# A change to a kernel

A Trainium2 kernel in raw Bass. Each change is traced through the code before it is run; then its result is given, and at the end why.

## The inputs

From the reference program:

~~~python
D_MODEL = 1024
BATCH = 1
SEQ = 512
DEPTH = 1
CHUNK = 64
QBLK = 128
MEM_LEN = 256
EPS = 1e-6
POOL_WIDTH = D_MODEL // 4
POOL_GROUPS = 4
POOL_GDIM = POOL_WIDTH // POOL_GROUPS
POOL_WINDOWS = (2, 4, 8, 16)
RWKV_WIDTH = D_MODEL // 4
RWKV_HEAD = 64
RWKV_HEADS = RWKV_WIDTH // RWKV_HEAD
D_DECAY_LORA = 64
D_AAA_LORA = 64
D_GATE_LORA = 128
RWKV_COLS = 3 * RWKV_WIDTH + D_DECAY_LORA + D_AAA_LORA + D_GATE_LORA
RWKV_SPLITS = tuple(int(i) for i in np.cumsum(
    [RWKV_WIDTH, RWKV_WIDTH, RWKV_WIDTH, D_DECAY_LORA, D_AAA_LORA]))
RWKV_GN_EPS = 64e-5
DIFF_WIDTH = D_MODEL // 2
DIFF_HEADS = 4
DIFF_VDIM = DIFF_WIDTH // DIFF_HEADS
DIFF_QK = DIFF_VDIM // 2
DIFF_COLS = 3 * DIFF_WIDTH
P_IN = POOL_WIDTH + RWKV_COLS + DIFF_COLS
XA_HEADS = 4
XA_HEAD = D_MODEL // XA_HEADS
D_FF = 2816
CONV_W = 3
F32 = jnp.float32
SGU_CHUNK = 128
SGU_GROUPS = 4
SGU_GROUP_DIM = 128
SGU_WIDTH = SGU_GROUPS * SGU_GROUP_DIM
N_HEADS = 8
HEAD_DIM = 64
IDX_HEADS = 8
IDX_DIM = 64
def setup_inputs(seed=0):
    out = dict(first_inputs(seed))
    for name, value in second_inputs(seed + 1).items():
        if name != "x":
            out[name + "_2"] = value
    for name, value in third_inputs(seed + 2).items():
        if name != "x":
            out[name + "_3"] = value
    return out
def setup_inputs(seed=0):
    import zlib
    import numpy as np
    out = dict(_drawn_inputs(seed))
    spreads = {}
    factors = {'xa_norm_g': 4.752, 'mem_norm_g': 3.297, 'xa_q_norm': 3.771, 'xa_k_norm': 4.059}
    for name, (base, spread) in spreads.items():
        noise = np.random.default_rng([zlib.crc32(name.encode()), seed]).standard_normal(out[name].shape)
        drawn = base * np.exp(spread * noise) if base else spread * noise
        out[name] = __import__('jax').numpy.asarray(drawn.astype(out[name].dtype))
    for name, factor in factors.items():
        out[name] = (out[name] * factor).astype(out[name].dtype)
    return out
~~~

## The kernel

This version passes the check below. Parts that the changes do not touch are left out, as marked.

~~~python
from contextlib import ExitStack, contextmanager
import math
import numpy as np
import concourse.bass as bass
from concourse import mybir
F32 = mybir.dt.float32
F32R = mybir.dt.float32r
ALU = mybir.AluOpType
ACT = mybir.ActivationFunctionType
AX = mybir.AxisListType.X
P = 128
D = 1024
# ... lines 13 to 22 left out
HD = 64
C3 = 88
NC3 = T3 // C3
# ... lines 26 to 32 left out
TOPK = 128
NEG = -1.0e30
# ... lines 35 to 58 left out
    ident = np.eye(P)
# ... lines 60 to 94 left out
    causal = np.where(i[None, :] <= i[:, None], 0.0, NEG)
    causal88 = np.zeros((P, 2 * C3))
    causal88[:C3, :C3] = np.where(np.arange(C3)[None, :] <= np.arange(C3)[:, None], 0.0, NEG)
    parts = {"c_square": sq, "c_levels_r": lr, "c_levels_g": lg, "c_recip_count": recip_count,
             "c_chunk_keep": chunk_keep, "c_gdn_keep": gdn_keep, "c_dist": dist, "c_cos": cos, "c_sin": sin,
             "c_causal": causal, "c_causal88": causal88}
# ... lines 101 to 135 left out
        at = slice(j * D // of, (j + 1) * D // of)
# ... lines 137 to 143 left out
        at = slice(j * D // of, (j + 1) * D // of)
# ... lines 145 to 148 left out
    def lo_upto(self, eng, n):
        while self.lo_next <= min(n, self.total - 1):
            self.split_lo(eng, self.lo_next)
            self.lo_next += 1
# ... lines 153 to 169 left out
    def __init__(self, K, ctx, steps, rows, shape, norm=None, parts=ROW_PARTS, at=None, split=0):
        self.parts, self.split = parts, split
        self.norm, self.tiles = norm, shape[0] if len(shape) > 1 else 1
        self.nc, self.slabs, self.rows, self.steps, self.n0 = K.nc, K.slabs, rows, steps, K.slabs.n
# ... lines 174 to 217 left out
    def ahead_lo(self, dve, steps):
        for i in steps:
            self.slabs.lo_upto(dve, self.n0 + min(i + 2, self.steps))
            if i + self.parts < self.steps:
                self._rows_lo(dve, i + self.parts)
# ... lines 223 to 229 left out
    nc.tensor.matmul(to, lhsT[0], rhs[0], start=start, stop=False)
    nc.tensor.matmul(to, lhsT[0], rhs[1], start=False, stop=False)
    return nc.tensor.matmul(to, lhsT[1], rhs[0], start=False, stop=stop)
def warm(K, bank, count, cols=512):
    for _ in range(count):
        K.nc.tensor.matmul(K.ps[:, bank, 0:cols], K.ident, K.sq[:, 0:cols], start=True, stop=True)
class Chain:
    def __init__(self, eng, sem):
        self.eng, self.sem, self.n = eng, sem, 0
# ... lines 239 to 242 left out
class Core:
    def __init__(self, nc, ctx, stream, total):
        self.nc, self.ctx = nc, ctx
        self.ps = ctx.enter_context(nc.psum_tensor("ps", [P, 8, 512], F32))
        self.slabs = Slabs(nc, ctx, stream, total)
# ... lines 248 to 251 left out
        self.xn = ctx.enter_context(nc.sbuf_tensor("xn", [P, KT, T3], F32))
        self.eps = ctx.enter_context(nc.sbuf_tensor("eps", [P, 7], F32))
        self.ident, self.ones, self.blk, self.rot, self.upper = (self.sq[:, n * P:(n + 1) * P] for n in range(5))
# ... lines 255 to 259 left out
        self.count, self.in_use, self.cleared = 0, [], []
    def sem(self, name):
        self.count += 1
        self.in_use.append(self.nc.alloc_semaphore(name=f"{name}_{self.count}"))
        return self.in_use[-1]
# ... lines 265 to 272 left out
        self.cleared, self.in_use = self.in_use, []
# ... lines 274 to 279 left out
    def pick(self, h, n, rows=8):
        return self.ident[0:rows, h:h + 1].to_broadcast((rows, n))
    def buf(self, ctx, name, shape, dtype=F32):
        self.count += 1
        return ctx.enter_context(self.nc.sbuf_tensor(f"{name}_{self.count}", shape, dtype))
    def next_at(self):
        return -(-self.nc.sbuf_base // WORD) * WORD
    def over(self, name, shape, at):
        return self.nc.alloc_sbuf_tensor_at(name, shape, F32R, offset=at)
    def at(self, name, shape, at):
        return self.nc.alloc_sbuf_tensor_at(name, shape, F32, offset=at)
# ... lines 291 to 295 left out
    def moving(self, ctx, name, shape, pitch=0, at=OPERAND_AT):
# ... lines 297 to 299 left out
    rows = space[:, 0:math.prod(shape[:-1]) * pitch].rearrange("p (r n) -> p r n", n=pitch)[:, :, 0:shape[-1]]
# ... lines 301 to 328 left out
    def __init__(self, K, ctx, src, dst, gain, cols, arrived=None):
        self.arrived = arrived
        self.K, self.src, self.dst, self.gain, (self.lo, self.hi) = K, src, dst, gain, cols
# ... lines 332 to 340 left out
        K, nc = self.K, self.K.nc
# ... lines 342 to 346 left out
        for rows, a, b in self.lots:
            nc.scalar.activation(self.rstd[0:rows, a:b], K.ps[0:rows, 3 + a:3 + b, 0], ACT.Sqrt, bias=K.eps_col[0:rows, :], scale=1.0 / D).then_inc(self.rooted, 1)
    def tensor(self, pe):
        K, nc = self.K, self.K.nc
# ... lines 351 to 360 left out
        K, nc = self.K, self.K.nc
# ... lines 362 to 377 left out
def norm_stage(K, src, dst, gain, cols, transfers=None):
# ... lines 379 to 396 left out
def residual_norm(K, ctx, gain, cols, arrived=None):
    return Norm(K, ctx, lambda k: K.h[:, k, :], lambda k: K.xn[:, k, :], gain, cols, arrived)
class Group:
    def __init__(self, feed, banks, first, steps, filled, filled_before=0, joint=False):
        self.feed, self.banks, self.first, self.steps, self.filled, self.joint = feed, banks, first, steps, filled, joint
        self.before = filled_before
# ... lines 403 to 435 left out
    def __init__(self, K, ctx, gain, n, scale=None, known=False, arrived=None, src=None, like=None, apart=False, at=OPERAND_AT):
        self.K, self.n, self.arrived, self.bias = K, n, arrived, K.eps_col
# ... lines 438 to 455 left out
        K = self.K
        self.gain, self.split, self.known, self.before = gain, split, known, None
# ... lines 458 to 461 left out
        self.split, self.before = True, before
# ... lines 463 to 472 left out
        self.K.nc.vector.scalar_tensor_tensor(out=self.lo[:, k], in0=self.shaped(self.src(k)), scalar=self.K.vec(self.gain, k),
                                              in1=self.hi[:, k].bitcast(F32), op0=ALU.mult, op1=ALU.subtract).then_inc(self.lo_ready, 1)
# ... lines 475 to 486 left out
        K = self.K
# ... lines 488 to 492 left out
        K = self.K
        act.wait_ge(self.summed, 1)
        for rows, a, b in self.lots:
# ... lines 496 to 498 left out
        for rows, a, b in self.lots:
            self.K.nc.vector.reciprocal(self.rstd[0:rows, a:b], self.rstd[0:rows, a:b]).then_inc(self.inverted, 1)
    def spreads(self, pe):
        K = self.K
# ... lines 503 to 508 left out
        K = self.K
# ... lines 510 to 515 left out
        self.h, self.gains, self.bias = K.h, gains, K.eps_squared
# ... lines 517 to 521 left out
        self.K.nc.vector.scalar_tensor_tensor(out=self.lo[:, k, META:T3], in0=self.h[:, k, 0:S], scalar=self.gains.both[:, k:k + 1],
                                              in1=self.hi[:, k, META:T3].bitcast(F32), op0=ALU.mult, op1=ALU.subtract).then_inc(self.lo_ready, 1)
# ... lines 524 to 549 left out
        self.K, self.ins, self.meta = K, ins, K.xn[:, :, 0:META]
# ... lines 551 to 554 left out
        K, nc = self.K, self.K.nc
# ... lines 556 to 565 left out
        self.K, self.h, self.to, self.rows, self.factor = K, K.h, K.xn, rows, factor
# ... lines 567 to 616 left out
    def __init__(self, K, rows, name, tiles, banks, behind=0, early=False, first=0):
        self.K, self.nc, self.slabs, self.rows, self.tiles, self.count = K, K.nc, K.slabs, rows, tiles, tiles + behind
        self.n = rows.n
        self.n0 = K.slabs.n
        K.slabs.n += self.count
        self.halves = [(0, self.n)] if self.n <= 512 else [(0, self.n // 2), (self.n // 2, self.n)]
        self.cut, self.first = banks, first
# ... lines 624 to 638 left out
    def product(self, pe, i, at=None, beside=None):
        slabs, rows, n = self.slabs, self.rows, self.n0 + i
        at = self.tile(i) if at is None else at
# ... lines 642 to 678 left out
        rows, slabs = self.rows, self.slabs
# ... lines 680 to 700 left out
        rows, slabs = self.rows, self.slabs
# ... lines 702 to 718 left out
    def ahead_lo(self, dve, i):
        self.slabs.lo_upto(dve, self.n0 + min(i + 3, self.count + 1))
class Ffn(Columns):
    def __init__(self, K, ctx, name, rows, ups, downs, parts=None):
# ... lines 723 to 732 left out
    def ahead_lo(self, dve, i):
        self.slabs.lo_upto(dve, self.n0 + min(i + 3, self.count))
    def tensor(self, pe):
        slabs, rows, nc = self.slabs, self.rows, self.nc
# ... lines 737 to 781 left out
    def add_residual(self, dve, cols, then=None):
# ... lines 783 to 808 left out
        self.K, self.then = K, then
# ... lines 810 to 832 left out
        K, feed, then = self.K, self.feed, self.then
# ... lines 834 to 843 left out
        self.K, self.minus_lambda, self.ins = K, minus_lambda, ins
# ... lines 845 to 867 left out
        self.K, self.u, self.y, self.ins, self.w = K, pool_u, y, ins, w
# ... lines 869 to 872 left out
        self.arrived, self.chain = K.sem("pool_arrived"), K.sem("pool_chain")
# ... lines 874 to 899 left out
        K = self.K
# ... lines 901 to 903 left out
        K = self.K
# ... lines 905 to 908 left out
def front_1_stage(K, y, pool_u, z, V, diff_qk, diff_v, dist, minus_lambda, pooled, ins):
    nc = K.nc
    POOL, QK, DV, TILES = 8, 10, 18, 22
# ... lines 912 to 924 left out
        rows = Rows(K, local, "mix_norm_g", S, arrived=K.x_arrived)
        cols = Columns(K, rows, "mix1", TILES, 6)
# ... lines 927 to 1177 left out
        self.K, self.nc, self.groups, self.sets = K, K.nc, groups, sets
# ... lines 1179 to 1182 left out
        at = flat[g * SQUARE:(g + 1) * SQUARE, n * self.per * self.unit + g * SQUARE:]
# ... lines 1184 to 1189 left out
        nc, rows = self.nc, self.groups * SQUARE
# ... lines 1191 to 1210 left out
        nc, rows = self.nc, self.groups * SQUARE
# ... lines 1212 to 1222 left out
def rwkv_chunk_stage(K, V, tok, out, ins):
    nc = K.nc
    (_, a_t, b_t, k_t, r_t, _, _) = V
    (a_tok, v_tok) = tok
    (x1, x2, rbk) = out
    rb, rk = rbk[0:CH], rbk[CH:P]
    PAIRS, LOTS = 2, 4
# ... lines 1230 to 1241 left out
        arrived, zeroed, b_zeroed, a_zeroed, unit_set, chain, a_ready, b_ready, r_ready, placed, ak_masked, rb_masked, w_filled, w_out, zh_filled, turned_h, zh_out, invh_out, dh_filled, low_out, low_ready, x_filled = (K.sem(f"rwkv_{n}") for n in (
            "masks_arrived", "blocks_zeroed", "b_zeroed", "A_zeroed", "unit_set", "chunk_chain", "a_blocks_ready", "b_blocks_ready", "r_blocks_ready",
            "inverses_placed", "ak_masked", "rb_masked", "w_filled", "w_out", "zh_filled", "turned_h", "zh_out", "invh_out", "dh_filled", "low_out", "low_ready", "x_filled"))
# ... lines 1245 to 1500 left out
def rwkv_scan_stage(K, V, tok, mats, y, memory):
# ... lines 1502 to 1505 left out
    PAIRS = 2
    with ExitStack() as local:
# ... lines 1508 to 1512 left out
        u_filled, u_ready, s_filled, s_ready, y_filled, y_out, chain, cleared = (K.sem(n) for n in (
# ... lines 1514 to 1667 left out
def head_norm_stage(K, groups, beside, jobs, tile_rows, tile_count):
# ... lines 1669 to 1679 left out
    with ExitStack() as local:
# ... lines 1681 to 1700 left out
        def take(e, n):
            src, place, t0, k = lots[n]
# ... lines 1703 to 1711 left out
        with K.stage() as block:
            @block.tensor
            def _(pe):
# ... lines 1715 to 1734 left out
                def spreads(n):
# ... lines 1736 to 1741 left out
                    for i, (a, b) in enumerate(token_tiles(n)):
                        if heads == 1:
                            value = rstd[0:b - a, n, i:i + 1].to_broadcast((b - a, P))
                        else:
                            value = pair[0:b - a, n % 2, i].rearrange("p h r -> p (h r)")
# ... lines 1747 to 1761 left out
            def _(act):
                for at in range(0, firsts[G], 2):
                    nc.scalar.activation(square[:, at, 0:sources[at].shape[-1]], sources[at], ACT.Square).then_inc(squared, 1)
                def roots(n):
                    _, _, width, times = groups[n]
                    act.wait_ge(summed, n + 1)
                    for rows, a, b in shares(n):
                        nc.scalar.activation(rstd[0:rows, n, a:b], sums_at(n, rows, a, b), ACT.Sqrt, bias=K.eps_times[times][0:rows, :], scale=times / width).then_inc(rooted, 1)
# ... lines 1770 to 1789 left out
            def _(dve):
# ... lines 1791 to 1808 left out
                for n in range(G + 2):
                    if n < G:
                        inverses(n)
                    if n >= 2:
                        applications(n - 2)
# ... lines 1814 to 1820 stand in the diff
    kmax = units[0][2]
    value_rows = value_rows or rows
    flat = K.ps[:].rearrange("p b n -> p (b n)")
    dts = (width + P - 1) // P
    drows = P if paired else min(width, P)
# ... lines 1826 to 1832 left out
    with ExitStack() as local:
        p = K.buf(local, "probs", [P, KEEP, parts, kmax * rows])
        s = K.buf(local, "scores", [P, 2, parts, kmax * rows]) if bias else None
# ... lines 1836 to 1841 stand in the diff
            lo = (u % 2) * 1024 + part * 512
            return flat[0:rows, lo:lo + n]
        def stream(sp):
            if woven:
                woven.sync(sp)
# ... lines 1847 to 1849 left out
        with K.stage() as block:
# ... lines 1851 to 1854 left out
            def _(pe):
                def score(u):
                    keys = units[u][2] * rows
                    if u >= 2:
                        pe.wait_ge(exped if bias is None else maxed, parts * (u - 1))
# ... lines 1860 to 1889 left out
                def values(u):
# ... lines 1891 to 1894 left out
                    for d in range(dts):
                        for t in range(kt):
                            last = nc.tensor.matmul(K.ps[0:drows, 6 + u % 2, d * rows:(d + 1) * rows], value(h, t, d), pT[0:value_rows, u % depth, t, :], start=t == 0, stop=t == kt - 1)
# ... lines 1898 to 1903 stand in the diff
                        woven.tensor(pe, n)
            @block.vector
            def _(dve):
                link = Chain(dve, chain)
                def maxima(u):
                    keys = units[u][2] * rows
# ... lines 1910 to 1949 left out
            def _(act):
# ... lines 1951 to 1959 left out
                def turned_out(u):
                    kt = units[u][2]
                    act.wait_ge(turned, u + 1)
                    if u >= depth:
                        act.wait_ge(o_filled, (u - depth) // 2 + 1 if paired else u - 1)
# ... lines 1965 to 1968 left out
                def out_pair(u):
                    m = u // 2
                    if u % 2:
                        act.wait_ge(o_filled, m + 1)
                        nc.scalar.activation(place(units[u], 0), K.ps[0:P, 6 + m % 2, 0:rows], ACT.Copy).then_inc(o_out, 1)
                def out(u):
                    act.wait_ge(o_filled, u + 1)
# ... lines 1976 to 1981 stand in the diff
                    turn(n, EXP, exps)
                    turn(n, TURN_OUT, turned_out)
                    turn(n, OUT, out_pair if paired else out)
                    if woven:
                        woven.scalar(act, n)
            @block.gpsimd
# ... lines 1988 to 1993 stand in the diff
                    pp = p[0:rows, u % KEEP]
                    inv = stat[0:rows, u % KEEP, 0, 3:4]
                    if parts == 1:
                        nc.gpsimd.tensor_scalar(pp[:, 0, 0:keys], pp[:, 0, 0:keys], inv, None, ALU.mult).then_inc(p_ready, 1)
                    else:
                        nc.gpsimd.tensor_scalar(factors[0:rows, u % KEEP, :], K.ident[0:rows, 0:rows], inv, None, ALU.mult).then_inc(spread, 1)
def mixer_1(K, y, ins):
    nc = K.nc
    with ExitStack() as mix:
        z = K.buf(mix, "rwkv_z", [P, 8, 1 + S])
        with ExitStack() as rec:
# ... lines 2005 to 2008 left out
            with ExitStack() as early:
# ... lines 2010 to 2012 left out
                minus_lambda = K.buf(early, "minus_lambda", [P, 1])
# ... lines 2014 to 2016 left out
                with ExitStack() as att:
                    biases = K.buf(att, "diff_bias", [P, 4, S])
                    units = [(h, i, i + 1) for h in range(4) for i in range(4)]
# ... lines 2020 to 2022 left out
                    def scores(unit, part, lo, hi, to):
# ... lines 2024 to 2026 left out
                    attention_stage(K, units, P, scores, lambda h, t, d: diff_v[:, t, h * P:(h + 1) * P],
                                    lambda unit, d: y[:, 4 + unit[0], unit[1] * P:(unit[1] + 1) * P],
                                    bias=lambda unit: biases[:, unit[0], (3 - unit[1]) * P:4 * P],
# ... lines 2030 to 2049 left out
def cross_front_stage(K, rows, q, k, y):
    nc = K.nc
    TILES = KT
    LANES = {2: [("k", 0)], 3: [("k", 1)], 4: [("q", 0)], 5: [("q", 1), ("k", 2)], 6: [("q", 2), ("k", 3)], 7: [("q", 3)]}
    line = [lane for i in sorted(LANES) for lane in LANES[i]]
    place = {lane: n for n, lane in enumerate(line)}
    with ExitStack() as local:
# ... lines 2057 to 2063 left out
        def width(lane):
# ... lines 2065 to 2067 left out
        with K.stage() as block:
# ... lines 2069 to 2096 left out
            def _(act):
# ... lines 2098 to 2104 left out
                def square_root(lane):
# ... lines 2106 to 2110 left out
                    nc.scalar.activation(root[:, n % 2, 0:width(lane)], K.ps[:, 6 + n % 2, 0:width(lane)], ACT.Sqrt,
                                         bias=K.eps_times[times], scale=times / (4 * HD)).then_inc(rooted, 1)
# ... lines 2113 to 2147 left out
def cross_attention(K, rows, o, k, v, ins):
    nc = K.nc
    with ExitStack() as xa:
        q = K.buf(xa, "xa_q", [P, KT, S])
        cross_front_stage(K, rows, q, k, o)
        def scores(unit, part, lo, hi, to):
# ... lines 2154 to 2160 left out
def conv_ffn_1(K, rows, y, then):
    nc = K.nc
    with ExitStack() as local:
# ... lines 2164 to 2170 left out
        conv, gelu, chain, multiplied = (K.sem(n) for n in ("conv_done", "gelu_done", "conv_chain", "ffn_multiplied"))
# ... lines 2172 to 2284 left out
def front_2_stage(K, sgu, rows, u, vg, q, v, k, k_odd, qi, ki, wi, scores, spare, ins):
# ... lines 2286 to 2300 left out
    place = {lane: n for n, lane in enumerate(line)}
    table, part, relu = spare[:, 0:2, :], spare[:, 2:4, :], spare[:, 4:6, :]
    wide_w = spare[:, 6, :]
    with ExitStack() as local:
        cols = Columns(K, rows, "front2", SLABS, 6)
        causal = K.buf(local, "causal", [P, P])
# ... lines 2307 to 2505 left out
def gates_select_stage(K, rows, gate, scores, mask, spare, ins):
    nc = K.nc
    TILES, ROUNDS, SHORT = 16, TOPK // 8, 6
    above, equal, work = spare[:, 0, :], spare[:, 1, :], spare[:, 2, :]
    with ExitStack() as local:
        cols = Columns(K, rows, "gates2", TILES, 8)
        causal = K.buf(local, "causal", [P, P])
# ... lines 2513 to 2516 left out
        arrived, chain = K.sem("causal_arrived"), K.sem("select_chain")
        with K.stage() as block:
            @block.sync
            def _(sp):
                sp.dma_start(causal[:], ins["c_causal"]).then_inc(arrived, 16)
                cols.sync(sp)
            @block.tensor
            def _(pe):
                for i in range(TILES):
                    if i >= cols.turns:
                        pe.wait_ge(drained, i - cols.turns + 1)
                    cols.product(pe, i)
            @block.gpsimd
# ... lines 2530 to 2536 stand in the diff
                for i in range(TILES):
                    cols.ahead_hi(act, i)
# ... lines 2539 to 2570 left out
class WovenMerge:
    BANKS, FIRST, SLABS, KS = (1, 3), 4, 4, 4
    def __init__(self, K, room, x, gate, merged):
        self.K, self.x, self.gate, self.merged = K, x, gate, merged
        self.n0 = K.slabs.n
        K.slabs.n += self.SLABS
        self.hi, self.lo = room.hi[:, 0:self.KS], room.lo[:, 0:self.KS]
        self.hi_ready, self.lo_ready, self.filled, self.drained = (
# ... lines 2579 to 2584 stand in the diff
        if not 0 <= m < KT:
            return
        slab, odd = self.n0 + m // 2, m % 2
# ... lines 2588 to 2612 left out
    def vector(self, dve, n):
        if n < self.KS:
            dve.wait_ge(self.hi_ready, n + 1)
            self.K.nc.vector.tensor_tensor(self.lo[:, n], self.x[:, n, :], self.hi[:, n].bitcast(F32), ALU.subtract).then_inc(self.lo_ready, 1)
# ... lines 2617 to 2661 left out
class Network2:
    TILES = FF2 // P
# ... lines 2664 to 2710 left out
    def gpsimd(self, pool):
        self.ffn.rows.add(pool)
def block_2_mixer(K, rows, y, ins):
    with ExitStack() as mix:
# ... lines 2715 to 2720 left out
        with ExitStack() as att:
            mask = K.buf(att, "dsa_mask", [P, 4, S])
            with ExitStack() as front:
                vg = K.buf(front, "sgu_v", [P, 4, S])
                ki = K.buf(front, "index_k", [P, 2, S])
                scores = {i: K.buf(front, "index_score", [P, (i + 1) * P]) for i in range(1, 4)}
# ... lines 2727 to 2734 left out
            attention_stage(K, [(h, i, i + 1) for h in range(8) for i in range(4)], P, part_scores,
                            lambda h, t, d: v[:, t, h * HD:(h + 1) * HD],
                            lambda unit, d: yb[:, unit[0] // 2, unit[1] * P:(unit[1] + 1) * P],
                            bias=lambda unit: mask[:, unit[1], 0:unit[2] * P], paired=True, depth=3,
                            woven=WovenMerge(K, rows, u, gate, lambda m: K.xn[:, m, 0:S]))
        merge_stage(K, yb, gate, lambda m: K.xn[:, m, 0:S])
FOX_HEADS = 8
GDN_HEADS = 8
QUAD = 4
# ... lines 2744 to 2801 left out
def mix_in_3_stage(K, network, fq, fk, fv, gin, wide_heads, causal, scale, factor, ins):
    nc = K.nc
    TILES, GDN, FV, FQ, FK = 25, 1, 13, 17, 21
# ... lines 2805 to 2808 left out
    with ExitStack() as local:
# ... lines 2810 to 2817 left out
        cleared = K.sem("heads_cleared")
# ... lines 2819 to 3021 left out
def gate_3_stage(K, rows, yf, yg, gates, merge_rows):
    nc = K.nc
    Z, TILES = 4, 20
# ... lines 3025 to 3115 left out
def gdn_rates_stage(K, wide_heads, q, q0, tok, last_decay, k_wide, zeroed, keys, values, rooms, ins):
    nc = K.nc
    heads = wide_heads[0:8]
    k_tok = k_wide[0:C3]
# ... lines 3120 to 3122 left out
    with ExitStack() as local:
        turned, turned_out, spread, chain, q_filled, q_out, last_in, picked, cleared, tiles_turned, tiles_out = (K.sem(n) for n in (
# ... lines 3125 to 3132 left out
        with K.stage() as block:
# ... lines 3134 to 3138 left out
            def _(pe):
# ... lines 3140 to 3158 left out
                for n in range(SPREADS):
# ... lines 3160 to 3162 left out
                    nc.tensor.matmul(K.ps[:, 2 + n % 2, 0:hi - lo], pair[:, i, :], wide_heads[:, 3, lo:hi], start=True, stop=True).then_inc(q_filled, 1)
# ... lines 3164 to 3167 left out
            def _(dve):
                link = Chain(dve, chain)
                nc.vector.tensor_copy(last_sum[:], wide_heads[:, 2, :].rearrange("h (c i) -> h c i", i=C3)[:, :, C3 - 1]).then_inc(last_in, 1)
# ... lines 3171 to 3176 left out
                nc.vector.tensor_tensor(tok[:, 3], sums, tok[:, 1], ALU.subtract).then_inc(turned_out, 1)
                for n in range(SPREADS):
                    i, (lo, hi) = n // 2, HALVES[n % 2]
                    dve.wait_ge(q_filled, n + 1)
                    nc.vector.tensor_tensor(q0[:, i, lo:hi], K.ps[:, 2 + n % 2, 0:hi - lo], q[:, i, lo:hi], ALU.mult).then_inc(q_out, 1)
            @block.scalar
            def _(act):
                heads_of = pair[:].rearrange("p i (o x) -> p (i o) x", x=HD)
                nc.scalar.activation(heads_of, K.ident[:, 0:8].unsqueeze(2).to_broadcast((P, 8, HD)), ACT.Copy).then_inc(picked, 1)
                def take(n):
                    _, to, _, count, key = lots[n]
                    act.wait_ge(tiles_turned, n + 1)
                    if key:
                        act.wait_ge(cleared, 1)
# ... lines 3191 to 3200 left out
            def _(pool):
                nc.gpsimd.memset(k_wide[HD:P], 0.0).then_inc(cleared, 1)
# ... lines 3203 to 3206 left out
                nc.gpsimd.memset(rooms.amat[0:HD, UNITS * C3:], 0.0).then_inc(starts_cleared, 1)
                pool.wait_ge(starts_cleared, 2)
                nc.gpsimd.memset(rooms.inverse[:], 0.0).then_inc(starts_cleared, 1)
# ... lines 3210 to 3212 left out
class GateRows:
# ... lines 3214 to 3225 left out
    def split_lo(self, k):
        return self.K.nc.vector.scalar_tensor_tensor(out=self.lo[k], in0=self.src(k), scalar=self.K.vec(self.gain, k),
                                                     in1=self.hi[k].bitcast(F32), op0=ALU.mult, op1=ALU.subtract)
LOTS = 2 * NC3
# ... lines 3230 to 3239 stand in the diff
        self.rhs = [K.at(f"gdn_beta_{name}", [P, 2, QUAD, HD], rows_at + 3 * wide + n * rhs) for n, name in enumerate(("v", "k"))]
        self.invT = K.at("gdn_invT", [P, UNITS * C3 + 8], inputs_at)
# ... lines 3242 to 3248 stand in the diff
    (amask, prod, inv), (bv, bk) = rooms.wides, rooms.rhs
    SH = [C3, QUAD, C3]
    SIDES = (slice(0, UNITS), slice(HD, HD + UNITS))
    TURNED = HD + UNITS
    PLACES = 2
    with ExitStack() as local:
        chain = K.sem("gdn_chain")
        (sums_filled, keys_filled, queries_filled, subtracted, absolute, exped, weighted, a_ready, attn_ready, attn_masked, inverse_cleared, taken, lower_in, lower_cleared,
         turning_cleared, solved, turning_in, turned_back, placed_dve, placed_act) = (K.sem(f"gdn_{n}") for n in (
# ... lines 3258 to 3268 left out
        def units(t, n, rows=slice(0, C3)):
# ... lines 3270 to 3304 left out
        with K.stage() as block:
            @block.tensor
            def _(pe):
# ... lines 3308 to 3374 left out
                pe.wait_ge(a_ready, LOTS)
                for g in range(GROUPS):
                    pe.wait_ge(attn_ready, LOTS if g == GROUPS - 1 else LOTS - 2)
                    rows = slice(g * SQUARE, (g + 1) * SQUARE)
                    for c in range(BASE):
                        for e in range(2):
                            last = nc.tensor.transpose(taken_bank(g, e)[:, c, :], columns(g, e, c), K.ident[rows, rows])
                    last.then_inc(taken, 1)
                warm(K, 7, 11)
                pe.wait_ge(turning_in, 2)
                for j in range(BASE):
                    b, r = divmod(j, 4)
# ... lines 3387 to 3392 stand in the diff
                link = Chain(dve, chain)
                def weigh(n):
                    dve.wait_ge(weighted, n + 1)
                    dve.wait_ge(keys_filled, n + 1)
                    at = units(amat, n)
                    nc.vector.scalar_tensor_tensor(out=at, in0=keys_bank(n), scalar=-1.0, in1=at, op0=ALU.mult, op1=ALU.mult).then_inc(a_ready, 1)
                    dve.wait_ge(queries_filled, n + 1)
                    nc.vector.tensor_tensor(own(attnT, n), queries_bank(n), own(attnT, n), ALU.mult).then_inc(attn_ready, 1)
                nc.vector.memset(lower[:], 0.0).then_inc(lower_cleared, 1)
                def subtract(n):
                    dve.wait_ge(sums_filled, n + 1)
# ... lines 3404 to 3413 stand in the diff
                    nc.vector.tensor_copy(lower[SIDES[1], g], taken_bank(g, 1)[:, :, BASE:SQUARE]).then_inc(lower_in, 1)
                dve.wait_ge(lower_in, 2 * GROUPS)
# ... lines 3416 to 3426 left out
                nc.vector.tensor_copy(turning[SIDES[1], :, :, 1, :].rearrange("p r g s -> p g s r"), inverse[SIDES[1]]).then_inc(turning_in, 1)
# ... lines 3428 to 3433 left out
                def step(n, l, second):
                    if second:
                        r, m = n % SPREAD, n // SPREAD
                        dve.wait_ge(d_filled[r], 3 * m + l + 1)
                        if l == TOP:
                            dve.wait_ge(placed_act, 3 if n >= LOTS // 2 else 2)
                            dve.wait_ge(placed_dve, 3)
                        lo = UP[l] if l else 0
# ... lines 3442 to 3448 stand in the diff
                for n in range(LOTS):
                    act.wait_ge(subtracted, n + 1)
                    nc.scalar.activation(own(attnT, n), own(attnT, n), ACT.Abs).then_inc(absolute, 1)
                    act.wait_ge(absolute, n + 1)
                    nc.scalar.activation(own(attnT, n), own(attnT, n), ACT.Exp, scale=-1.0).then_inc(exped, 1)
# ... lines 3454 to 3457 left out
                act.wait_ge(queries_filled, LOTS)
                nc.scalar.activation(invT[:], K.ident[:, 0:1].to_broadcast((P, UNITS * C3 + 8)), ACT.Copy, scale=0.0).then_inc(inverse_cleared, 1)
                act.wait_ge(solved, 1)
                act.wait_ge(turning_cleared, 1)
                nc.scalar.activation(turning[SIDES[0], :, :, 0, :].rearrange("p r g s -> p g s r"), inverse[SIDES[0]], ACT.Copy).then_inc(turning_in, 1)
# ... lines 3463 to 3473 left out
                def result(n):
# ... lines 3475 to 3477 left out
                    nc.scalar.activation(own(value, n), K.ps[0:C3, 2 * r, 0:QUAD * HD].rearrange("p (i j) -> p i j", j=HD), ACT.Copy).then_inc(x_out[r], 1)
# ... lines 3479 to 3482 left out
            def _(pool):
                def top(n):
# ... lines 3485 to 3488 left out
                    nc.gpsimd.tensor_tensor(amask[0:C3, r], units(amat, n), masks[:, 0:1, :].to_broadcast(SH), ALU.mult).then_inc(masked[r], 1)
                nc.gpsimd.memset(turning[:], 0.0).then_inc(turning_cleared, 1)
                pool.wait_ge(turning_cleared, 1)
                for n in range(LOTS):
                    pool.wait_ge(exped, n + 1)
# ... lines 3494 to 3499 stand in the diff
                    keys, values = (own(t.rearrange("p c (h i) -> p c h i", i=HD), n) for t in (k_tok, v_tok[:]))
                    nc.gpsimd.tensor_tensor(bv[0:C3, n % 2], values, over(0, n, HD), ALU.mult)
                    nc.gpsimd.tensor_tensor(bk[0:C3, n % 2], keys, over(2, n, HD), ALU.mult).then_inc(rhs_ready, 1)
                    pool.wait_ge(rhs_ready, n + 1)
                    nc.gpsimd.tensor_tensor(keys, keys, over(3, n, HD), ALU.mult)
                    if n + SPREAD < LOTS:
# ... lines 3506 to 3521 stand in the diff
            return K.ps[0:rows, b, 0:QUAD * i].rearrange("p (h i) -> p h i", i=i)
        with K.stage() as block:
            @block.tensor
            def _(pe):
                def outputs(c, pairs_of):
                    for i in range(*pairs_of):
                        to = pairs(P, 4 + c % 2, C3)[:, i, :]
                        nc.tensor.matmul(to, state[:, c % 2, i, :], q0[:, i, c * C3:(c + 1) * C3], start=True, stop=False)
                        for o in range(2):
# ... lines 3531 to 3538 stand in the diff
                        pe.wait_ge(s_ready, 2 * c)
                    for i in range(QUAD):
                        last = nc.tensor.matmul(pairs(C3, c % 2, P)[:, i, :], kcdT[:, c, i, :], s[:, i, :], start=True, stop=True)
                    last.then_inc(v_filled, 1)
                    if c:
                        outputs(c - 1, (QUAD // 2, QUAD))
                    pe.wait_ge(v_ready, c + 1)
                    for i in range(QUAD):
                        last = nc.tensor.matmul(pairs(P, 2 + c % 2, P)[:, i, :], k_tail[:, c, i * P:(i + 1) * P],
                                                vn[:, c % 2, 2 * i:2 * i + 2, :].rearrange("p o v -> p (o v)"), start=True, stop=True)
                    last.then_inc(s_filled, 1)
                    if c >= 2:
                        pe.wait_ge(y_out, c - 1)
                    outputs(c, (0, QUAD // 2))
                outputs(NC3 - 1, (QUAD // 2, QUAD))
# ... lines 3554 to 3562 stand in the diff
                        dve.wait_ge(y_filled, c - 1)
                    grid = K.ps[0:C3, c % 2, 0:H * HD].rearrange("p (h i) -> p h i", i=HD)
                    nc.vector.scalar_tensor_tensor(out=vn[0:C3, c % 2], in0=grid, scalar=-1.0, in1=value[:, c], op0=ALU.mult, op1=ALU.add).then_inc(v_ready, 1)
                    for o in range(2):
                        link(nc.vector.tensor_tensor(kept[half[o]], state[half[o], c % 2, :, half[o]], last_decay[half[o], :, c:c + 1].to_broadcast((HD, QUAD, HD)), ALU.mult))
                    dve.wait_ge(s_filled, c + 1)
                    if c:
                        dve.wait_ge(y_filled, c)
                    for o in range(2):
                        nc.vector.tensor_tensor(state[half[o], (c + 1) % 2, :, half[o]], pairs(P, 2 + c % 2, P)[half[o], :, half[o]], kept[half[o]], ALU.add).then_inc(s_ready, 1)
# ... lines 3573 to 3575 left out
                    dve.wait_ge(s_ready, 2 * (c + 1))
            @block.scalar
            def _(act):
                for c in range(NC3):
                    for k in range(KT * c // NC3, KT * (c + 1) // NC3):
                        gate_rows.split_hi(k).then_inc(hi_ready, 1)
                    act.wait_ge(y_filled, c + 1)
                    nc.scalar.activation(y[:, :, c * C3:(c + 1) * C3], pairs(P, 4 + c % 2, C3), ACT.Copy).then_inc(y_out, 1)
# ... lines 3584 to 3703 left out
    def gpsimd(self, pool):
        nc = self.K.nc
        for m in range(1, KT - 2):
            pool.wait_ge(self.squared, m + 1)
            if m > 1:
                pool.wait_ge(self.added, m - 1)
            nc.gpsimd.tensor_tensor(self.total, self.square[:, 0] if m == 1 else self.total, self.square[:, m], ALU.add).then_inc(self.added, 1)
        pool.wait_ge(self.kept, 1)
        pool.wait_ge(self.gained_ready, KT)
        for m in self.OTHERS:
            nc.gpsimd.tensor_tensor(self.gained(m), self.gained(m), self.scale, ALU.mult).then_inc(self.normed_too, 1)
# ... lines 3715 to 3744 left out
def conv_ffn_3(K, rows, out):
    nc = K.nc
    with ExitStack() as local:
# ... lines 3748 to 3754 left out
        conv, silu, chain, multiplied = (K.sem(n) for n in ("conv3_done", "silu_done", "conv3_chain", "ffn3_multiplied"))
# ... lines 3756 to 3811 left out
def block_3(K, ins, out):
    with ExitStack() as mix:
# ... lines 3814 to 3818 left out
        wide_heads = K.buf(mix, "head_rates", [P, 4, T3])
# ... lines 3820 to 3822 left out
        gin = K.buf(mix, "gdn_in", [P, 12, 3 + T3])
        yg = gin[:, 0:4, 3:3 + T3]
        gate_lo_at = K.next_at()
        K.buf(mix, "gate_rows_room", [P, T3])
        with ExitStack() as fox:
            scale = K.buf(fox, "branch3_scale", [P, T3])
            causal = K.buf(fox, "causal88", [C3, C3])
            fk = K.buf(fox, "fox_k", [P, FOX_HEADS, T3])
            fv = K.buf(fox, "fox_v", [P, NC3, 512])
            mix_in_3_stage(K, network, fq, fk, fv, gin, wide_heads, causal, scale[:], factor[:], ins)
            K.h, K.xn = normed, fq
            def scores(unit, part, lo, hi, to):
                h, i, _ = unit
                return K.nc.tensor.matmul(to, fq[:, h, i * C3:(i + 1) * C3], fk[:, h, lo:hi], start=True, stop=True)
# ... lines 3837 to 3843 stand in the diff
            last_decay = K.buf(gdn, "gdn_last_decay", [P, QUAD, NC3])
            wide_k = K.buf(gdn, "gdn_k_tok", [P, NC3, 512])
# ... lines 3846 to 3851 stand in the diff
            with ExitStack() as early:
                rooms = ChunkRooms(K, early, fq_at, gin_at, heads_at)
# ... lines 3854 to 3861 stand in the diff
        merge_3_stage(K, yf, yg, gates, merge_rows, lambda m: K.xn[:, m, :])
    with ExitStack() as span:
# ... lines 3864 to 3929 left out
def paired(w, cols):
# ... lines 3931 to 3958 left out
~~~

## The check

Each version is built for the chip and then run in the instruction-level simulator with its race detector on. The run must end, and the outputs must be finite and agree with the reference within bounds. A version can fail by a data race, a semaphore race, a deadlock, NaN or inf, wrong values, a read of memory that it has not written, or a refusal by the build. The simulator fills memory that was never written with NaN and refuses most reads of bytes that still belong to an earlier tile.

## Change 1, to the kernel above

~~~diff
--- before.py
+++ after.py
@@ -1814,7 +1814,7 @@
                     for m in lots_at(n):
                         if m % 2:
                             take_odd(dve, m)
-def attention_stage(K, units, rows, scores, value, place, bias=None, diagonal=None, parts=1, minus_lambda=None, width=HD, value_rows=None, first=None, woven=None, paired=False, depth=2):
+def attention_stage(K, units, rows, scores, value, place, bias=None, diagonal=None, parts=1, ramp=False, minus_lambda=None, width=HD, value_rows=None, first=None, woven=None, paired=False, depth=2):
     nc = K.nc
     U = len(units)
     units = sorted(units, key=lambda unit: -unit[2])
@@ -1836,6 +1836,7 @@
         pT = K.buf(local, "probsT", [P, depth, kmax, rows])
         stat = K.buf(local, "softmax_stats", [P, KEEP, parts, 4])
         factors = K.buf(local, "softmax_factors", [P, KEEP, rows]) if parts == 2 else None
+        started = K.buf(local, "softmax_started", [P, 1])[:] if ramp else None
         padded, spread, scored, maxed, exped, inverted, p_ready, turned, pT_out, o_filled, o_out, chain = (K.sem(n) for n in (
             "att_padded", "factors_spread", "scored", "maxed", "exped", "inverted", "p_ready", "p_turned", "pT_out", "o_filled", "o_out", "att_chain"))
         def bank(u, part, n):
@@ -1898,6 +1899,8 @@
                     last.then_inc(o_filled, 1)
                 for n in range(U + VALUE):
                     turn(n, 0, score)
+                    if ramp and n == 1:
+                        warm(K, 7, 1)
                     turn(n, VALUE, value_pair if paired else values)
                     turn(n, TURN, transposes)
                     if woven:
@@ -1976,6 +1979,8 @@
                     for d in range(dts):
                         ins = nc.scalar.activation(place(units[u], d), K.ps[0:drows, 6 + u % 2, d * rows:(d + 1) * rows], ACT.Copy)
                     ins.then_inc(o_out, 1)
+                if ramp:
+                    nc.scalar.activation(started, K.ident[:, 0:1], ACT.Exp)
                 if value_rows > rows:
                     act.wait_ge(padded, 1)
                 for n in range(U + OUT):
@@ -1988,6 +1993,8 @@
             def _(pool):
                 if value_rows > rows:
                     nc.gpsimd.memset(pT[HD:value_rows], 0.0).then_inc(padded, 1)
+                if woven:
+                    woven.gpsimd(pool)
                 for u in range(U):
                     keys = units[u][2] * rows
                     pool.wait_ge(inverted, parts * u + 1)
@@ -2530,7 +2537,7 @@
             def _(pool):
                 cols.start_lo(pool)
                 for i in range(TILES):
-                    cols.ahead_lo(pool, i)
+                    K.slabs.lo_upto(pool, cols.n0 + min(i + 3, TILES))
             @block.scalar
             def _(act):
                 cols.start_hi(act)
@@ -2579,6 +2586,8 @@
             K.sem(f"merge_{n}") for n in ("rows_hi_ready", "rows_lo_ready", "tile_filled", "tile_drained"))
     def sync(self, sp):
         self.K.slabs.refill(sp, self.n0 + 1, self.SLABS)
+    def gpsimd(self, pool):
+        self.K.slabs.lo_upto(pool, self.n0 + 1)
     def tensor(self, pe, n):
         K, slabs = self.K, self.K.slabs
         m, k = divmod(n - self.FIRST, self.KS)
@@ -3230,10 +3239,12 @@
 UNITS, GROUPS, SPREAD = QUAD * LOTS, 3, 3
 class ChunkRooms:
     def __init__(self, K, ctx, rows_at, inputs_at, heads_at):
-        self.masks = K.buf(ctx, "gdn_masks", [C3, 2, C3])
+        self.values_at = K.next_at()
         self.inverse = K.buf(ctx, "gdn_inverses", [P, GROUPS, BASE, BASE])
         self.pick_at = K.next_at()
         K.buf(ctx, "gdn_pick_room", [P, QUAD * P + 8])
+        self.new_values = K.at("gdn_new_values_room", [P, 2, GDN_HEADS, HD], self.values_at)
+        self.masks = K.buf(ctx, "gdn_masks", [C3, 2, C3])
         self.amat = K.buf(ctx, "gdn_A", [P, UNITS * C3 + 8])
         wide, rhs = 4 * SPREAD * QUAD * C3, 4 * 2 * QUAD * HD
         self.wides = [K.at(f"gdn_{name}", [P, SPREAD, QUAD, C3], rows_at + n * wide) for n, name in enumerate(("A_level", "prod", "inv"))]
@@ -3242,7 +3253,7 @@
         self.turning = K.at("gdn_turning", [P, BASE, GROUPS, 2, BASE], inputs_at + 4 * 8 * (3 + T3))
         self.lower = K.at("gdn_lower", [P, GROUPS, BASE, BASE], heads_at)
         self.part = K.at("gdn_lower_part", [P, GROUPS, BASE * BASE // 4], heads_at + 4 * GROUPS * BASE * BASE)
-def gdn_chunk_stage(K, gin, wide_heads, tok, k_tok, v_tok, out, rooms):
+def gdn_chunk_stage(K, gin, wide_heads, tok, k_tok, v_tok, out, rooms, state):
     nc = K.nc
     (kcdT, value, attnT) = out
     masks, amat, invT, inverse, lower, part, turning = rooms.masks, rooms.amat, rooms.invT, rooms.inverse, rooms.lower, rooms.part, rooms.turning
@@ -3387,6 +3398,7 @@
                     last = nc.tensor.transpose(K.ps[0:GROUPS * SQUARE, 4 + b, r * P:r * P + TURNED],
                                                turning[0:TURNED, j].rearrange("p g e s -> p (g e s)"), K.ident[0:TURNED, 0:TURNED])
                 last.then_inc(turned_back, 1)
+                warm(K, 0, 2)
                 run(step, result)
             @block.vector
             def _(dve):
@@ -3404,10 +3416,12 @@
                     nc.vector.tensor_tensor(own(attnT, n), sums_bank(n), over(1, n, C3), ALU.subtract).then_inc(subtracted, 1)
                 for n in range(2):
                     subtract(n)
-                for n in range(LOTS):
-                    if n + 2 < LOTS:
-                        subtract(n + 2)
-                    weigh(n)
+                for c in range(NC3):
+                    if c < NC3 - 1:
+                        for n in (2 * c + 2, 2 * c + 3):
+                            subtract(n)
+                    for n in (2 * c, 2 * c + 1):
+                        weigh(n)
                 dve.wait_ge(lower_cleared, 1)
                 for g in range(GROUPS):
                     dve.wait_ge(taken, g + 1)
@@ -3442,7 +3456,9 @@
                         at = units(invT, n, slice(0, UP[l]))[:, :, lo:lo + WIDTH[l]]
                         nc.vector.tensor_tensor(at, bank(2 * r, UP[l], WIDTH[l]), at, ALU.add).then_inc(d_added[r], 1)
                 def result(n):
-                    pass
+                    if n == 3:
+                        dve.wait_ge(turning_in, 2)
+                        nc.vector.memset(rooms.new_values[HD:P], 0.0)
                 run(step, result)
             @block.scalar
             def _(act):
@@ -3494,6 +3510,7 @@
                     nc.gpsimd.tensor_tensor(units(amat, n), own(attnT, n), over(0, n, C3), ALU.mult).then_inc(weighted, 1)
                 for n in range(SPREAD):
                     top(n)
+                nc.gpsimd.memset(state[:], 0.0)
                 for n in range(LOTS):
                     if n >= 2:
                         pool.wait_ge(x_filled[(n - 2) % SPREAD], 2 * ((n - 2) // SPREAD) + 2)
@@ -3506,16 +3523,16 @@
                         top(n + SPREAD)
                     pool.wait_ge(attn_ready, n + 1)
                     nc.gpsimd.tensor_tensor(own(attnT, n), own(attnT, n), masks[:, 1:2, :].to_broadcast(SH), ALU.mult)
-def gdn_scan_stage(K, mats, k_tail, q0, last_decay, y, gate_rows):
+def gdn_scan_stage(K, mats, k_tail, q0, last_decay, y, gate_rows, state, values_at):
     nc = K.nc
     (kcdT, value, attnT) = mats
     H = GDN_HEADS
     with ExitStack() as local:
-        state = K.buf(local, "gdn_state", [P, 2, QUAD, P])
+        assert K.next_at() == values_at
+        vn = K.buf(local, "gdn_new_values", [P, 2, H, HD])
         kept = K.buf(local, "gdn_kept", [P, QUAD, HD])
-        vn = K.buf(local, "gdn_new_values", [P, 2, H, HD])
-        cleared, v_filled, v_ready, s_filled, s_ready, y_filled, y_out, chain = (K.sem(n) for n in (
-            "gdn_cleared", "gdn_v_filled", "gdn_v_ready", "gdn_s_filled", "gdn_s_ready", "gdn_y_filled", "gdn_y_out", "gdn_scan_chain"))
+        v_filled, v_ready, s_filled, s_ready, y_filled, y_out, chain = (K.sem(n) for n in (
+            "gdn_v_filled", "gdn_v_ready", "gdn_s_filled", "gdn_s_ready", "gdn_y_filled", "gdn_y_out", "gdn_scan_chain"))
         hi_ready = K.sem("gate_rows_hi_ready")
         half = [slice(o * HD, (o + 1) * HD) for o in range(2)]
         def pairs(rows, b, i):
@@ -3531,8 +3548,6 @@
                             last = nc.tensor.matmul(to[half[o]], vn[:, c % 2, 2 * i + o, :], attnT[:, c, 2 * i + o, :], start=False, stop=True)
                     if pairs_of[1] == QUAD:
                         last.then_inc(y_filled, 1)
-                warm(K, 6, 2)
-                pe.wait_ge(cleared, 2)
                 for c in range(NC3):
                     s = state[:, c % 2]
                     if c:
@@ -3554,9 +3569,6 @@
             @block.vector
             def _(dve):
                 link = Chain(dve, chain)
-                nc.vector.memset(state[:], 0.0).then_inc(cleared, 1)
-                nc.vector.memset(vn[HD:P], 0.0).then_inc(cleared, 1)
-                dve.wait_ge(cleared, 2)
                 for c in range(NC3):
                     dve.wait_ge(v_filled, c + 1)
                     if c >= 2:
@@ -3837,7 +3849,7 @@
             attention_stage(K, [(h, i, i + 1) for h in range(FOX_HEADS) for i in range(NC3)], C3, scores,
                             lambda h, t, d: fv[:, t, h * HD:(h + 1) * HD],
                             lambda unit, d: yf[:, unit[0] // 2, unit[1] * C3:(unit[1] + 1) * C3],
-                            diagonal=causal[:], value_rows=P, paired=True, depth=4)
+                            diagonal=causal[:], value_rows=P, ramp=True, paired=True, depth=4)
         with ExitStack() as gdn:
             q0 = K.buf(gdn, "gdn_q0", [P, 4, T3])
             tok = K.buf(gdn, "gdn_tok_rates", [C3, 4, NC3, 8])
@@ -3846,6 +3858,7 @@
             k_tok, v_tok = wide_k[0:C3], K.buf(gdn, "gdn_v_tok", [C3, NC3, 512])
             kcdT = K.buf(gdn, "gdn_kcdT", [P, NC3, QUAD, C3])
             attnT = K.buf(gdn, "gdn_attnT", [P, NC3, GDN_HEADS, C3])
+            state = K.buf(gdn, "gdn_state", [P, 2, QUAD, P])
             value = v_tok[:].rearrange("p c (h i) -> p c h i", i=HD)
             lo_at = [gin_at + 4 * 8 * (3 + T3) + 4 * T3 * t for t in range(4)] + [heads_at + 4 * T3 * t for t in (0, 1, 3)] + [gate_lo_at]
             rows = GateRows(K, fq_at, lo_at, factor[:, FROM:T3], "norm_mix_w_3")
@@ -3854,8 +3867,8 @@
                 gdn_rates_stage(K, wide_heads, gin[:, 0:4, 3:3 + T3], q0, tok, last_decay, wide_k, (attnT,),
                                 gin[:, 4:8, 3:3 + T3], (gin[:, 8:12, 3:3 + T3], v_tok), rooms, ins)
                 mats = (kcdT, value, attnT)
-                gdn_chunk_stage(K, gin, wide_heads, tok, k_tok, v_tok, mats, rooms)
-            gdn_scan_stage(K, mats, wide_k, q0, last_decay, yg, rows)
+                gdn_chunk_stage(K, gin, wide_heads, tok, k_tok, v_tok, mats, rooms, state)
+            gdn_scan_stage(K, mats, wide_k, q0, last_decay, yg, rows, state, rooms.values_at)
         gates = K.buf(mix, "branch3_gates", [P, 16, T3])
         merge_rows = K.moving(mix, "rows", [ROW_PARTS, 2, 2, TAIL // 2], HALF)
         gate_3_stage(K, rows, yf, yg, gates, merge_rows)
~~~

### Trace

1. Hunks in order.
- `attention_stage`: new `ramp`; buffer `started` [P,1]; `warm(K, 7, 1)` at n == 1 (PSUM bank 7); an Exp from `K.ident[:, 0:1]` into `started`; `woven.gpsimd(pool)`.
- `gates_select_stage`: Pool's `lo_upto` limit becomes `min(i + 3, TILES)`.
- `WovenMerge.gpsimd`: `lo_upto(pool, n0 + 1)`.
- `ChunkRooms`: `values_at`, alias `new_values` over `inverse` and the pick room; `masks` allocated later.
- `gdn_chunk_stage`: `warm(K, 0, 2)` (bank 0); subtract/weigh reordered; VectorE memset of `new_values[HD:P]`; Pool memset of `state`.
- `gdn_scan_stage`: `vn` first, with an assert; `cleared`, two memsets, two waits and `warm(K, 6, 2)` removed.
- `block_3`: `ramp=True`; `state` allocated in `gdn`.

2. `warm(K, 7, 1)`: can it meet another engine on bank 7? Scores start at `(u % 2) * 1024 + part * 512`, banks 0 and 2 with parts = 1. Bank 7 is read by `out_pair` as `6 + m % 2`, first for m = 1, behind `act.wait_ge(o_filled, m + 1)`. `o_filled` comes from value matmuls later in TensorE's stream than n == 1. The Trainium skill, PSUM page, states that matmuls complete in program order, so the warm write precedes those increments. The transposes' banks are left out. The value groups open with `start=t == 0` in `values`; `value_pair` is left out.

3. The Exp into `started`: SBUF to SBUF, fp32, legal on ScalarE. It reads the constant `ident`, and no printed line reads `started`. No other access touches those bytes in the stage.

4. Slab splitting. Old limit: `min(i + 3, count + 1)` with count = 16. At i = 0 it is 3, at i = 13 it is 16, at i = 14 and 15 it is 17. The new limit stops at 16. Slab n0+17 is the merge's `n0 + 1`, since `WovenMerge.n0` follows the 16 gates slabs when nothing intervenes. `woven.gpsimd` is meant to split that slab: `lo_next` is 17 past the gates' n0 at the end of the gates stage. `split_lo`'s waits are left out. Its hi half and DMA would have to come from an earlier stage or from ScalarE and SP work that does not wait on Pool; the printed lines show no cycle.

5. Subtract/weigh order. T3 is left out; with 512 tokens plus META and C3 = 88, NC3 = 6 and LOTS = 12 fit. Old: s0 s1 s2 w0 s3 w1 s4 w2. New: s0 s1, s2 s3 w0 w1, s4 s5 w2 w3, ..., s10 s11 w8 w9, then w10 w11 at c = 5. All twelve of each occur.
Deadlock question: s3 now precedes w0, and waits `sums_filled >= 4`. If TensorE's sums for lot 3 waited on `a_ready >= 1`, VectorE would hang. `weighted` for lot 0 needs only s0 through `subtracted`, `absolute`, `exped`, so that chain is free. TensorE's fill loop is left out; the pairing 2c, 2c+1 matches LOTS = 2 * NC3, but the printed lines do not decide it.

6. `warm(K, 0, 2)` writes all of bank 0 after `turned_back`'s transposes. Who last read bank 0? The sums, keys and queries banks are read by subtract and weigh. TensorE has waited `a_ready >= LOTS` and, at the last group, `attn_ready >= LOTS`, which cover every weigh read; subtract reads are covered through `subtracted`, `exped`, `weighted`, `a_ready`. `taken_bank` is read by the copies into `lower`, ending in `dve.wait_ge(lower_in, 2 * GROUPS)`, ahead of VectorE's `turning_in` increment. TensorE waits `turning_in >= 2`, and only two increments exist, one VectorE, one ScalarE. Later readers of banks `2 * r` wait on `z_filled`, `d_filled` or `x_filled`, issued after the warm. The placing reads use banks `4 + b`.

7. VectorE memset of `new_values[HD:P]`. Size: 2·8·64·4 = 4096 bytes from `values_at`. The pick room is 520·4 = 2080 bytes. `inverse` is 3·BASE²·4 bytes. UNITS = 48, `turning` rows GROUPS·2·BASE = GROUPS·SQUARE gives SQUARE = 2·BASE, and 3·SQUARE ≤ 128 with 88 = 4·22 (`3 * m + l` levels: 11→22→44→88 has three) suggests BASE = 11 or 22 is open. The transposes `divmod(j, 4)` into banks `4 + b` allow BASE ≤ 16, so BASE = 11, SQUARE = 22. Check against `lower_part`: `BASE * BASE // 4` = 30, a floor, possible. Check against rows: 3·22 = 66 of 88 rows, with pairs of diagonal blocks per square, two sides: 3 groups × 2 × 48 units = 288 blocks, 6 per unit. 88/6 is not whole, so BASE is ceil-like: 16, SQUARE = 32, and 3·32 = 96 ≥ 88, which also explains the `+ 8` padding of `amat` (88 + 8 = 96). That corrects the guess: BASE = 16.

8. Bytes with BASE = 16: `inverse` = 3·256·4 = 3072; plus 2080 gives 5152 ≥ 4096. The alias covers `inverse` and 1024 bytes of the pick room, and stops short of `masks` (88 partitions) and `amat`, which is why `masks` moved. Last readers of `inverse`: the ScalarE copy of `SIDES[0]` and the VectorE copy of `SIDES[1]` (partitions 64–111, overlapping). Both increment `turning_in`; `dve.wait_ge(turning_in, 2)` stands directly before the memset. The pick room's `pair` belongs to the rates stage, an earlier block. Whether `result(3)` is called on VectorE lies in `run`, left out; ScalarE's `result(n)` serves every lot.

9. `vn` in the scan stage. After `early` closes, `next_at()` returns to the value recorded at the start of `ChunkRooms`, as `values_at` is taken before any allocation there and `state` sits in `gdn` below it. The assert holds on the printed lines. `vn` has the same shape and address, but a different name. Rows 0–87 are written per chunk by the `scalar_tensor_tensor`; rows 88–127 are read by the matmuls as `vn[:, c % 2, ...]` and were last written as `gdn_new_values_room`. Values are zeros. Would the simulator refuse them as another tile's bytes? The kernel is raw Bass and reuses bytes under other names with `K.at` and `K.over`; here the reader is a fresh `sbuf_tensor` allocation, and no printed line writes rows 88–127 under the name `gdn_new_values`. The Trainium skill does not say how ownership is tracked; the check states that most reads of bytes still belonging to an earlier tile are refused. The first such read is `vn[:, 0, 0:2, :]` at c = 0 after `v_ready >= 1`.

10. `state`: same tensor in both stages, zeroed by Pool with no semaphore; no other access in the chunk stage. The scan's first read is in the next block, so the order rests on the stage boundary, left out. Removed waits: `pe.wait_ge(cleared, 2)`, `dve.wait_ge(cleared, 2)`; both guarded only the removed memsets.

11. Space: `state` adds 2·4·128·4 = 4096 bytes during the rates and chunk stages and through the end of `gdn`; the total cannot be formed.

12. Weighing. The races close on printed waits: bank 0 and the alias memset on `turning_in >= 2`, bank 7 on `o_filled`. Steps 4, 5 and 11 rest on unseen lines. Step 9 is the same on every schedule: partitions 88–127 of `vn` are last written under `gdn_new_values_room` and first read under `gdn_new_values`, with the only write under the latter name removed. The forecast is a refusal of that read in the scan's first state matmul.

Verdict before the run: it reads memory that it has not written, or goes out of bounds (chance of passing: 42 in 100).

### Result

The version read memory that it had not written, or went out of bounds.

~~~text
RuntimeError: Attempt to read data for sbuf tensor gdn_new_values_573 (id: 188) accessed memory that's potentially conflicting with
  - gdn_new_values_room_18635 (line 290, 
~~~

## Trying a fix

Step 9 found this fault. The message's reader, gdn_new_values_573 (id 188), is the scan's vn; gdn_new_values_room_18635 (line 290, in at; the rest is cut) is the aliased writer. The scan must use that written tensor, with its bytes still reserved.

~~~diff
--- before.py
+++ after.py
@@ -3524,11 +3524,12 @@
                     pool.wait_ge(attn_ready, n + 1)
                     nc.gpsimd.tensor_tensor(own(attnT, n), own(attnT, n), masks[:, 1:2, :].to_broadcast(SH), ALU.mult)
-def gdn_scan_stage(K, mats, k_tail, q0, last_decay, y, gate_rows, state, values_at):
+def gdn_scan_stage(K, mats, k_tail, q0, last_decay, y, gate_rows, state, rooms):
     nc = K.nc
     (kcdT, value, attnT) = mats
     H = GDN_HEADS
     with ExitStack() as local:
-        assert K.next_at() == values_at
-        vn = K.buf(local, "gdn_new_values", [P, 2, H, HD])
+        assert K.next_at() == rooms.values_at
+        K.buf(local, "gdn_new_values_space", [P, 2, H, HD])
+        vn = rooms.new_values
         kept = K.buf(local, "gdn_kept", [P, QUAD, HD])
         v_filled, v_ready, s_filled, s_ready, y_filled, y_out, chain = (K.sem(n) for n in (
@@ -3869,5 +3870,5 @@
                 mats = (kcdT, value, attnT)
                 gdn_chunk_stage(K, gin, wide_heads, tok, k_tok, v_tok, mats, rooms, state)
-            gdn_scan_stage(K, mats, wide_k, q0, last_decay, yg, rows, state, rooms.values_at)
+            gdn_scan_stage(K, mats, wide_k, q0, last_decay, yg, rows, state, rooms)
         gates = K.buf(mix, "branch3_gates", [P, 16, T3])
         merge_rows = K.moving(mix, "rows", [ROW_PARTS, 2, 2, TAIL // 2], HALF)
~~~

The memset of rows 64 to 127, the scan's writes of rows 0 to 87 and its matmul reads now use one tensor. The reservation keeps the same 4096 bytes, so kept stays clear and the space total is unchanged; nothing accesses the reservation itself. The assert still ties both addresses. The remaining risk is a fault in the later scan or a race report that this refusal hid, which leaves a pass clearly likelier. Chance of passing: 87 in 100.

The patched version passed the check.

The pass confirms that the read is accepted once the memset, the scan's writes and its reads share one tensor, and that no later fault was hidden; the patched version was not run on a chip. The patch only quiets the check: addresses, bytes and instructions are as before. It gives up no part of the change. The three edits were run together only.

## Why change 1 failed

The deciding rule comes from the check and the message: in most reads, bytes that belong to another tensor may not be read under a new name, even at the same address. In the kernel before the change, `nc.vector.memset(vn[HD:P], 0.0)` wrote rows 64–127 under `vn`'s own name. With the assert tying the address to `values_at`, a chip would read the same zeros (not run); only the checker objects.

The trace in hindsight. The forecast of a refusal was right, and step 9 decided it; that the read is the first state matmul is likely, since the part of the message shown names no instruction. Step 7 called BASE = 22 open although its own bound excludes it, since 3·44 = 132 is above 128. It then took "BASE = 11, SQUARE = 22" and replaced it with 16 and 32; both are inferences, since BASE, SQUARE and T3 are not printed, so the 3072 and 5152 bytes of step 8 and NC3 = 6 in step 5 rest on a guess. Step 11 overstates the space: the scan, the last stage in `gdn`, already held a `gdn_state` of the same shape, so the 4096 bytes are added only during the rates and chunk stages. Steps 2, 4, 5, 6, 8, 10 and 11 rested partly on left-out lines. Step 12 goes too far with "The races close on printed waits": step 10 had rested the order of `state` on a stage boundary that is left out, and the count of two `turning_in` increments in step 6 covers only the printed lines. The patched version keeps all of that code, so in the simulator those doubts (slab split, subtract/weigh deadlock, `state` ordering, space) are settled, and the message shows that the assert held.

To carry over. When a clearing memset moves to an earlier stage through an address alias, check that every byte the later stage reads was last written under the tensor name that reads it, including padding partitions that the later stage never writes.
